# A change to a kernel

A Trainium2 kernel in raw Bass. Each change is traced through the code before it is run; then its result is given, and at the end why.

## The inputs

From the reference program:

~~~python
D_MODEL = 1024
BATCH = 1
SEQ = 1024
DEPTH = 1
GRID_W = 64
CTX_LEN = 256
D_MIX = D_MODEL
D_MLSTM = D_MIX // 2
D_CONV = D_MIX - D_MLSTM
M_HEADS = 4
V_DIM = D_MLSTM // M_HEADS
QK_DIM = V_DIM // 2
D_QK = M_HEADS * QK_DIM
N_GATES = 4 * M_HEADS
CHUNK = 128
CONV_WIDTH = 31
N_EXPERTS = 64
TOP_K = 8
D_EXPERT = D_MODEL // 4
D_SHARED = D_EXPERT
ROUTE_SCALE = 2.5
EXPERT_BLOCK = 128
EPS = 1e-6
IN_SPLITS = (D_QK, 2 * D_QK, 2 * D_QK + D_MLSTM, 2 * D_QK + 2 * D_MLSTM,
             2 * D_QK + 2 * D_MLSTM + N_GATES, 2 * D_QK + 2 * D_MLSTM + N_GATES + D_CONV)
D_IN = 2 * D_QK + 2 * D_MLSTM + N_GATES + 2 * D_CONV
CHUNK_2 = 64
LEFT_CHUNKS = 8
BAND = LEFT_CHUNKS + 1
ATTN_HEADS = 8
HEAD_DIM = 64
D_ATTN = ATTN_HEADS * HEAD_DIM
MAX_REL = 256
REL_FUTURE = CHUNK_2 - 1
N_REL = REL_FUTURE + MAX_REL + 1
D_SSM = D_MODEL // 2
SSM_GROUP = 16
SSM_GROUPS = D_SSM // SSM_GROUP
SSM_STATE = 64
STEP_MIN = 0.001
STEP_MAX = 0.1
N_BRANCH = 2
N_GROUPS = 4
TOP_K_2 = 2
def setup_inputs(seed=0):
    out = dict(first_inputs(seed))
    for name, value in second_inputs(seed + 1).items():
        if name != "x":
            out[name + "_2"] = value
    return out
def setup_inputs(seed=0):
    import zlib
    import numpy as np
    out = dict(_drawn_inputs(seed))
    spreads = {}
    factors = {'conv_ln_b': 2.819,
     'mix_norm_gain_2': 3.657,
     'b_gate_2': 8.0,
     'q_gain_2': 8.0,
     'k_gain_2': 5.985,
     'rel_bias_2': 5.44,
     'ssm_lambda_re_2': 64.0,
     'ssm_log_step_2': 18.887,
     'ssm_b_re_2': 31.728,
     'ssm_b_im_2': 24.624,
     'ssm_c_re_2': 28.848,
     'ssm_c_im_2': 24.952,
     'b_glu_2': 23.275,
     'group_bias_2': 46.705,
     'expert_bias_2': 33.413,
     'ssm_lambda_im_2': 6.289,
     'ffn_norm_gain_2': 4.721}
    for name, (base, spread) in spreads.items():
        noise = np.random.default_rng([zlib.crc32(name.encode()), seed]).standard_normal(out[name].shape)
        drawn = base * np.exp(spread * noise) if base else spread * noise
        out[name] = jnp.asarray(drawn.astype(out[name].dtype))
    for name, factor in factors.items():
        out[name] = (out[name] * factor).astype(out[name].dtype)
    return out
~~~

## The kernel

This version passes the check below. Parts that the changes do not touch are left out, as marked.

~~~python
import math
from contextlib import ExitStack
import concourse.bass as bass
from concourse import mybir
F32 = mybir.dt.float32
F32R = mybir.dt.float32r
I32 = mybir.dt.int32
ACT = mybir.ActivationFunctionType
ALU = mybir.AluOpType
AX_X = mybir.AxisListType.X
P = 128
D = 1024
KD = D // P
T = 1024
NT = T // P
CTX = 256
NC = CTX // P
EPS = 1e-6
NEG = -1.0e30
H1, DK, DV = 4, 64, 128
D_QK, D_V = H1 * DK, H1 * DV
C_QK, C_V, C_O, C_GT = 0, 2 * D_QK, 2 * D_QK + D_V, 2 * D_QK + 2 * D_V
N_GT = 4 * H1
C_GA = C_GT + N_GT
D_CONV = 512
C_GB = C_GA + D_CONV
KC = D_CONV // P
TAPS = 31
GRID = 64
ROWS = T // GRID
PAD = TAPS // 2
STEPS = NC + NT
# ... lines 33 to 35 left out
class Chain:
    def __init__(self, nc, name):
        self.sem, self.n = nc.alloc_semaphore(name), 0
    def then(self, ins):
        self.n += 1
        return ins.then_inc(self.sem, 1)
    def wait(self, eng):
        eng.wait_ge(self.sem, self.n)
# ... lines 44 to 48 left out
def setup(nc, A, out):
    s = State()
    s.nc, s.A, s.out = nc, A, out
    sb = lambda name, shape, dt=F32: nc.alloc_sbuf_tensor(name, shape, dt)
    s.psum = nc.alloc_psum_tensor("psum", [P, 8 * 512], F32)
    s.bank = [s.psum[:, i * 512:(i + 1) * 512] for i in range(8)]
    s.ident = sb("ident", [P, P])
    s.ones = sb("ones", [P, P])
# ... lines 57 to 65 left out
    with nc.sbuf_tensor("x_cut", [P, NT, D], F32) as s.x_cut:
        pass
    s.x = sb("x", [P, NT, D])
    with nc.sbuf_tensor("hT_cut", [P, KD, T], F32) as s.hT_cut:
        pass
    s.hT = sb("hT", [P, KD, T])
    s.x_sums = sb("x_sums", [P, NT])
    s.act_c = Chain(nc, "act_own")
# ... lines 74 to 80 left out
def sem(s, name):
    s.sems.append(s.nc.alloc_semaphore(name))
    return s.sems[-1]
# ... lines 84 to 89 left out
def stage_condition(s):
    nc, A = s.nc, s.A
    with nc.sbuf_tensor("v1", [P, P], F32) as v1, nc.sbuf_tensor("v2", [18, P], F32) as v2, \
            nc.sbuf_tensor("v3", [TAPS * KC, P], F32) as v3, \
            nc.sbuf_tensor("wada", [P, 2, KD, D], F32) as wada, \
            nc.sbuf_tensor("ada_rows", [66, D], F32) as rows:
# ... lines 96 to 106 left out
        with nc.Block() as block:
# ... lines 108 to 156 left out
            def _(act):
# ... lines 158 to 180 left out
                act.activation(section(rows, 1), section(s.psum, 1)[:, 4 * 512:6 * 512], ACT.Copy).then_inc(rows_moved, 1)
# ... lines 182 to 199 left out
class LaterSections:
    TILES, KH = 8, KD // 2
    def __init__(self, s, at, slots, products, part, gain_row):
        self.s, self.at, self.slots, self.products, self.part, self.gain_row = s, at, slots, products, part, gain_row
        self.product_ready, self.added = sem(s, "ada_product_ready"), sem(s, "ada_added")
# ... lines 205 to 207 left out
    def load(self, pool):
        A, s = self.s.A, self.s
        src = A["w_ada"][0].rearrange("(h k p) n -> h p k n", p=P, h=2)
        for h in range(2):
            c0 = (2 + 3 * h) * D
            pool.dma_start(s.gpost[:, h, :], A["b_ada"][0:1, c0:c0 + D].to_broadcast([P, D])).then_inc(self.rows_in, 16)
        n_gain = 0
        for q in range(2 * self.TILES):
# ... lines 216 to 221 left out
            if kh == 0 and (2 + j // 2) % 3 == 2:
# ... lines 223 to 225 left out
                pool.dma_start(self.gain_row[:, j % 2, :], A[name][0:1, (j % 2) * 512:(j % 2) * 512 + 512].to_broadcast([P, 512])).then_inc(self.gain_in[j % 2], 16)
# ... lines 227 to 229 left out
    def multiply(self, act, q):
# ... lines 231 to 233 left out
        for k in range(self.KH):
            n = self.KH * q + k
            if n >= 2:
                act.wait_ge(self.added, n - 1)
            act.activation(self.products[:, n % 2, :], self.slots[q % 2][:, k, :], ACT.Copy,
                           scale=s.cond[:, kh * self.KH + k, 0:1]).then_inc(self.product_ready, 1)
        act.wait_ge(self.product_ready, self.KH * (q + 1))
        act.sem_inc(self.ada_used, 1)
    def add(self, pool, q):
# ... lines 243 to 246 left out
        for k in range(self.KH):
            n = self.KH * q + k
            pool.wait_ge(self.product_ready, n + 1)
            if kh == 0 and k == 0:
                pool.tensor_copy(to, self.products[:, n % 2, :]).then_inc(self.added, 1)
            else:
                pool.wait_ge(self.added, n)
                pool.tensor_tensor(to, to, self.products[:, n % 2, :], ALU.add).then_inc(self.added, 1)
    def tensor(self, pe, j, bank):
        s = self.s
        pe.wait_ge(self.added, 2 * self.KH * (j + 1))
# ... lines 258 to 262 left out
    def finish(self, dve, j, bank):
# ... lines 264 to 278 left out
        dve.sem_inc(self.finished, 1)
def stage_norm(s, name, src, n_tiles, dst, gain, shift, loaded=None, rows_to=None, sums=None, keep=None, also=None):
    nc = s.nc
    G = min(4, n_tiles)
    with nc.sbuf_tensor(f"{name}_sq", [P, 2, D], F32) as sq, \
            nc.sbuf_tensor(f"{name}_xn", [P, n_tiles, D], F32) as xn, \
            nc.sbuf_tensor(f"{name}_ss", [P, n_tiles], F32) as ss, \
            nc.sbuf_tensor(f"{name}_rs", [P, n_tiles], F32) as rs:
        summed, inverted, rooted = sem(s, f"{name}_summed"), sem(s, f"{name}_inverted"), sem(s, f"{name}_rooted")
        normed, turned, moved_a, moved_v = (sem(s, f"{name}_{x}") for x in ("normed", "turned", "moved_a", "moved_v"))
        with nc.Block() as block:
# ... lines 290 to 321 left out
            def _(dve):
# ... lines 323 to 338 left out
                for i in range(0, KD * n_tiles // G, 2):
# ... lines 340 to 342 left out
                    if shift:
                        dve.tensor_scalar(to, of, gain(k), shift(k), ALU.mult, ALU.add).then_inc(moved_v, 1)
                    else:
                        dve.tensor_scalar(to, of, gain(k), None, ALU.mult).then_inc(moved_v, 1)
            @block.tensor
            def _(pe):
                for i in range(KD * n_tiles // G):
# ... lines 350 to 352 left out
                    if i >= 8:
                        pe.wait_ge((moved_v, moved_a)[i % 2], (i - 8) // 2 + 1)
# ... lines 355 to 358 left out
def project_plan():
    gab = lambda m, between=(): [("gb", m, 0), ("ga", m, 0), *between, ("gb", m, 1), ("ga", m, 1)]
    last = [entry for i, part in enumerate((("gb", 3, 0), ("ga", 3, 0), ("gb", 3, 1), ("ga", 3, 1))) for entry in (part, ("gate", i, 0))]
    v = lambda t0, t1: [(kind, t, 0) for t in range(t0, t1) for kind in ("v", "gt")]
    qk = [("qk", m, n) for n in range(3) for m in range(4) if n < 2 or m >= 2]
    plan = gab(0) + [None]
# ... lines 365 to 371 stand in the diff
    nc, A = s.nc, s.A
    plan = project_plan()
    by_act = ("kt", "gb")
    place = []
    count = {True: 0, False: 0}
# ... lines 377 to 393 stand in the diff
                nc.sbuf_tensor("ada_gain", [P, 2, 512], F32) as gain_row:
            at = [i for i, entry in enumerate(plan) if entry[0] == "ada"]
            slots = [s.x[:, t:t + 2, :].rearrange("p t (a n) -> p (t a) n", n=512) for t in (2, 4)]
            later = LaterSections(s, at, slots, s.x[:, 6, :].rearrange("p (a n) -> p a n", n=512), part, gain_row)
            later.tile_done = tile_done
            parts_at = {at[j] - lead: 2 * j + kh for j in range(len(at)) for kh, lead in ((0, 2), (1, 1))}
            @block.sync
# ... lines 401 to 407 stand in the diff
                weights.load(sp, 1, C_V, "v")
                sp.wait_ge(tile_done, gated[3] + 1)
                weights.load_gates(sp, 1)
                sp.wait_ge(tile_done, last_of["v"] + 1)
                weights.load(sp, 1, C_O, "o")
            @block.tensor
            def _(pe):
                for i, (kind, a, n) in enumerate(plan):
# ... lines 416 to 422 stand in the diff
                    if kind == "ada":
# ... lines 424 to 430 stand in the diff
                            last = pe.matmul(bank[:, 0:N_GT if kind == "gt" else 512], h[:, k], w[:, k],
                                             start=(k == 0), stop=(k == KD - 1))
                    elif kind == "kt":
                        if i == first["kt"]:
                            pe.wait_ge(moved_v, place[last_of["qk"]])
                        for m in range(2):
                            last = pe.transpose(bank[:, m * P:(m + 1) * P], s.qkT[:, 2 + m, a * P:(a + 1) * P], s.ident[:, :])
                    else:
                        width = CTX if n == 2 else 512
                        h = s.hcT if n == 2 else s.hT[:, :, n * 512:(n + 1) * 512]
                        if kind == "qk":
# ... lines 442 to 449 left out
            def _(dve):
                dve.wait_ge(biases_in, 64)
# ... lines 452 to 454 left out
                def taps(count):
                    nonlocal taps_done
                    for _ in range(min(count, TAPS * (n_sig // 2) - taps_done)):
# ... lines 458 to 460 left out
                        if tap == 0:
                            dve.wait_ge(moved_v, place[gated[2 * m + 1]])
# ... lines 463 to 467 left out
                for i, (kind, a, n) in enumerate(plan):
                    taps({"kt": 1, "gt": 1, "ada": 0, "gate": 0}.get(kind, 4))
# ... lines 470 to 473 left out
                    if kind == "ada":
                        later.finish(dve, a, bank)
                        dve.sem_inc(moved_v, 1)
                        continue
                    if kind == "gate":
                        gates.vector(dve, a, bank)
                        c.wait(dve)
                        dve.sem_inc(moved_v, 1)
                        continue
                    if kind == "qk":
                        width = CTX if n == 2 else 512
                        bias = s.vec[:, VEC["b_qk"] + a:VEC["b_qk"] + a + 1]
                        moved = dve.tensor_scalar(s.qkT[:, a, n * 512:n * 512 + width], bank[:, 0:width], bias,
                                                  DK ** -0.5 if a >= 2 else 1.0, ALU.add, ALU.mult)
                    elif kind == "v":
                        moved = dve.tensor_tensor(s.v_aug[:, a, :, 0:DV], bank[:, :].rearrange("p (h v) -> p h v", h=H1),
# ... lines 490 to 503 stand in the diff
                        taps(TAPS)
                        dve.wait_ge(sig_ready, n_sig + 1)
                        bias = s.vec[:, VEC["b_gab"] + a:VEC["b_gab"] + a + 1]
                        to = s.upad[:, n * ROWS // 2:(n + 1) * ROWS // 2, PAD:PAD + GRID]
                        moved = dve.scalar_tensor_tensor(to, bank[:, :].rearrange("p (r w) -> p r w", w=GRID), bias,
# ... lines 509 to 511 left out
                    moved.then_inc(moved_v, 1)
                    if i == last_of["gt"]:
                        dve.wait_ge(moved_v, place[i])
# ... lines 515 to 518 left out
            def _(act):
                n_sig = 0
                for i, (kind, a, n) in enumerate(plan):
                    if i in parts_at:
                        later.multiply(act, parts_at[i])
                    if i == last_of["gt"]:
# ... lines 525 to 533 stand in the diff
                    act.wait_ge(tile_done, i + 1)
                    if kind == "kt":
                        act.activation(s.k_tok[:, a, :], bank[:, 0:2 * P], ACT.Copy).then_inc(moved_a, 1)
                    else:
                        if n_sig >= 2:
                            act.wait_ge(moved_v, place[gated[n_sig - 2]])
                        bias = s.vec[:, VEC["b_gab"] + 4 + a:VEC["b_gab"] + 5 + a]
                        act.activation(sig[:, n_sig % 2, :], bank[:, :], ACT.Sigmoid, bias=bias).then_inc(moved_a, 1)
                        act.wait_ge(moved_a, place[i])
                        act.sem_inc(sig_ready, 1)
                        n_sig += 1
            @block.gpsimd
            def _(pool):
                c = s.pool_c
                c.then(pool.memset(s.v_aug[:, :, :, DV:DV + 1], 1.0))
                pool.memset(s.upad[:, :, :], 0.0).then_inc(pads_set, 1)
# ... lines 550 to 555 left out
class Gates:
# ... lines 557 to 567 left out
    def logs(self, dve):
# ... lines 569 to 574 left out
        c.wait(dve)
# ... lines 576 to 610 left out
    def vector(self, dve, step, bank):
# ... lines 612 to 622 left out
        elif step == 2:
# ... lines 624 to 637 left out
            c.wait(dve)
            dve.sem_inc(self.mt_ready, 1)
        else:
            c.link(dve, dve.tensor_copy(s.NMT[:, :], bank[0:NCOL, 0:P]))
class MixerWeights:
    AT = 196576
    def __init__(self, s):
        self.ring = s.nc.alloc_sbuf_tensor_at("w_ring", [P, 2, KD, 512], F32, offset=self.AT)
        self.w_in = s.A["w_in"][0].rearrange("(k p) n -> p k n", p=P)
        self.ready = {k: sem(s, f"w_{k}_in") for k in ("qk", "v", "gt", "o", "gab0", "gab1")}
    def load(self, sp, slot, c0, name, to=0, n=512):
        for k in range(0, KD, 4):
            sp.dma_start(self.ring[:, slot, k:k + 4, to:to + n], self.w_in[:, k:k + 4, c0:c0 + n]).then_inc(self.ready[name], 16)
# ... lines 651 to 660 left out
    s.mixer_weights = MixerWeights(s)
def mixer_inputs(s):
    nc = s.nc
    sb = lambda name, shape: s.mixer.enter_context(nc.sbuf_tensor(name, shape, F32))
    stage_norm(s, "norm_c", s.ctx_tok, NC, s.hcT, lambda k: s.mod[:, 1, k, 1:2], lambda k: s.mod[:, 0, k, 1:2], s.ctx_in, also=s.mixer_weights.load_first)
    stage_norm(s, "norm_x", s.x, NT, s.hT, lambda k: s.mod[:, 1, k, 0:1], lambda k: s.mod[:, 0, k, 0:1], s.x_in)
    s.gates = sb("gates", [P, STEPS, N_GT])
    s.qkT = sb("qkT", [P, 4, T + CTX])
    s.k_tok = sb("k_tok", [P, STEPS, D_QK])
    s.v_aug = sb("v_aug", [P, STEPS, H1, DV + 1])
    s.sig_o = s.x[:, NT // 2:NT, :].rearrange("p t (a n) -> p (t a) n", a=2)
    s.upad, s.y = sb("upad", [P, ROWS, GRID + 2 * PAD]), sb("conv_y", [P, KC, T])
    s.E, s.EM, s.MX, s.EI, s.EN, s.WS, s.EA = (sb(n, [P, STEPS, 2, H1]) for n in ("E", "EM", "MX", "EI", "EN", "WS", "EA"))
# ... lines 674 to 679 stand in the diff
    pairs = [(j, d, k) for j in range(STEPS) for d in range(2) for k in range(H1 // 2)]
    P0 = NC * H1
    PS = (STEPS - 1) * H1
    NV = len(pairs) - P0
    W = DV + 1
    s.h = s.x[:, 0:NT // 2, :].rearrange("p t (a n) -> p (t a) n", a=2)
# ... lines 686 to 692 stand in the diff
    lanes = lambda i: slice(i * DK, (i + 1) * DK)
    with ExitStack() as stack:
        sb = lambda n, shape: stack.enter_context(nc.sbuf_tensor(n, shape, F32))
        neg_mask, decay, pt = sb("neg_mask", [P, 2, P]), sb("decay", [P, 2, H1, P]), sb("pt", [P, 2, 2, P])
        wv, state, inter, hsum = (sb(n, [P, 2, 2, W]) for n in ("wv", "c_state", "inter", "hsum"))
        dn, EA2 = sb("dn", [P, 2, 2, 2]), sb("EA2", [P, STEPS, 2, H1 // 2])
        of_head, of_group, group_of = sb("of_head", [NCOL, H1]), sb("of_group", [NCOL, 2 * STEPS]), sb("group_of", [NCOL, 2 * STEPS])
        NM_high, NM_low = (sb(f"NM_{n}", [NCOL, P]) for n in ("high", "low"))
        NM4 = [sb(f"NM4_{n}", [NCOL, H1, P]) for n in ("high", "low")]
        R = lambda ap: ap.bitcast(F32R)
        masks_set, maxima_set, maxima_done, masked, exp_ready = (sem(s, f"m_{x}") for x in ("masks_set", "maxima_set", "maxima_done", "masked", "exp_ready"))
        scores_done, pt_ready, wv_ready, local_done, state_moved = (sem(s, f"m_{x}") for x in ("scores_done", "pt_ready", "wv_ready", "local_done", "state_moved"))
# ... lines 705 to 710 stand in the diff
        with nc.Block() as block:
            @block.gpsimd
            def _(pool):
                c = s.pool_c
                for p, (j, d, k) in enumerate(pairs[:PS]):
# ... lines 716 to 723 left out
                    for i in range(2):
                        h = 2 * k + i
                        pool.tensor_scalar(wv[:, p % 2, i, :], s.v_aug[:, tile_of(j, d), h, :], s.WS[:, j, d, h:h + 1],
                                           None, ALU.mult).then_inc(wv_ready, 1)
            @block.tensor
            def _(pe):
                def maxima(g):
                    for i in range(2):
                        last = pe.matmul(s.bank[6].rearrange("p (h n) -> p h n", h=H1), R(group_of[:, NC * 2 + g:NC * 2 + g + 1]).to_broadcast([NCOL, P]),
                                         R(NM4[i][:, :, :]), start=(i == 0), stop=(i == 1))
                    last.then_inc(maxima_done, 1)
                def scores(v):
                    j, d, k = pairs[P0 + v]
                    t0 = tile_of(j, d) * P
                    for i in range(2):
# ... lines 739 to 744 stand in the diff
                        last.then_inc(mean_done, 1)
                for p, (j, d, k) in enumerate(pairs):
                    v = p - P0
                    if v in (-4, -3):
                        n = v + 4
                        for m in range(KC):
                            pe.wait_ge(squared, n * KC + m + 1)
                            last = pe.matmul(s.bank[4 + n][:, :], s.ones[:, :], sqy[:, m, n * N:(n + 1) * N], start=(m == 0), stop=(m == KC - 1))
                        last.then_inc(var_done, 1)
                    if v == 0:
                        pe.wait_ge(centred, 2 * KC)
                    if v == 1:
                        pe.wait_ge(var_read, 2)
                    if v == -1:
                        pe.wait_ge(maxima_set, 1)
                        maxima(0)
                        scores(0)
                    if v >= 0:
                        t0, bank = tile_of(j, d) * P, out_banks(v)
                        if v >= 2:
                            pe.wait_ge(combined, v - 1)
                        pe.wait_ge(state_moved, p - H1 + 1)
                        for i in range(2):
                            pe.matmul(s.bank[bank + i][:, 256:256 + W], s.qkT[lanes(i), k, t0:t0 + P], state[lanes(i), d, k, :],
                                      start=True, stop=True)
                        pe.wait_ge(pt_ready, v + 1)
                        if v + 1 < NV:
                            scores(v + 1)
                        for i in range(2):
# ... lines 774 to 779 stand in the diff
                    if p < PS:
                        pe.wait_ge(wv_ready, 2 * (p + 1))
                        if p >= 1:
# ... lines 783 to 791 stand in the diff
                    j, d, _ = pairs[P0 + 2 * g]
                    act.wait_ge(masked, g + 1)
                    for h in range(H1):
                        one = decay[:, g % 2, h, :]
# ... lines 796 to 807 stand in the diff
                    if v >= 2:
                        act.wait_ge(combined, v - 1)
                    for i in range(2):
                        h = 2 * k + i
                        act.activation(inter[:, v % 2, i, :], s.bank[out_banks(v) + i][:, 256:256 + W], ACT.Copy,
# ... lines 813 to 815 left out
                    for t, h in ended[2 * r:2 * r + 2]:
                        act.wait_ge(state_moved, H1 * j)
                        s.act_c.wait(act)
                        square(t, h)
# ... lines 820 to 825 stand in the diff
                        s.act_c.wait(act)
                        square(t, h)
                s.act_c.wait(act)
            @block.vector
            def _(dve):
                c = s.dve_c
                heads = lambda i: s.EA[lanes(i), :, :, :].rearrange("p j d (k i) -> p (j d k) i", i=2)[:, :, i]
                unit = s.ident[0:NCOL, 0:NCOL]
                c.then(dve.memset(state[:, :, :, :], 0.0))
                for i in range(2):
                    c.then(dve.tensor_copy(EA2[lanes(i), :, :, :].rearrange("p j d k -> p (j d k)"), heads(i)))
# ... lines 837 to 844 left out
                c.wait(dve)
                dve.sem_inc(maxima_set, 1)
# ... lines 847 to 851 left out
                def mask(g):
# ... lines 853 to 855 left out
                    dve.wait_ge(maxima_done, g + 1)
                    dve.tensor_tensor(decay[:, g % 2, :, :], s.bank[6].rearrange("p (h n) -> p h n", h=H1),
                                      neg_mask[:, d:d + 1, :].to_broadcast([P, H1, P]), ALU.add).then_inc(masked, 1)
                def weights(v):
                    k = pairs[P0 + v][2]
                    dve.wait_ge(exp_ready, 2 * (v + 1))
                    dve.wait_ge(scores_done, v + 1)
                    if v >= 2:
                        dve.wait_ge(num_done, v - 1)
                    dve.tensor_tensor(pt[:, v % 2, :, :], both(0)[:, :, 0:P], decay[:, v // 2 % 2, 2 * k:2 * k + 2, :],
                                      ALU.mult).then_inc(pt_ready, 1)
                for p, (j, d, k) in enumerate(pairs):
                    v = p - P0
                    if v % 2 == 1 and 0 <= v + 1 < NV:
                        mask((v + 1) // 2)
                    if 0 <= v + 1 < NV:
                        weights(v + 1)
                    if v >= 0:
                        dve.wait_ge(inter_ready, 2 * (v + 1))
                        H, D2 = hsum[:, v % 2, :, :], dn[:, v % 2, :, :]
                        dve.tensor_tensor(H, both(out_banks(v))[:, :, 0:W], inter[:, v % 2, :, :], ALU.add).then_inc(combined, 1)
# ... lines 877 to 881 left out
                        t = tile_of(j, d)
                        first = j < (bwd_tile(t) if not d else t + NC)
                        for i in range(2):
                            h = 2 * k + i
                            to = s.h[:, t, h * DV:(h + 1) * DV]
                            if first:
                                c.then(dve.tensor_scalar(to, H[:, i, 0:DV], D2[:, i, 1:2], None, ALU.mult))
                            else:
                                c.then(dve.scalar_tensor_tensor(to, H[:, i, 0:DV], D2[:, i, 1:2], to, ALU.mult, ALU.add))
# ... lines 891 to 897 stand in the diff
                        dve.wait_ge(var_done, n + 1)
                        dve.tensor_scalar(s.rstd_y[:, n * N:(n + 1) * N], s.bank[4 + n][:, :], 1.0 / D_CONV, EPS,
                                          ALU.mult, ALU.add).then_inc(var_read, 1)
                    if INVERT <= v < INVERT + 2 * KC:
                        dve.wait_ge(var_read, 2)
                        dve.reciprocal(piece(v - INVERT), piece(v - INVERT)).then_inc(y_inv, 1)
                    if SCALE <= v < SCALE + 2 * KC:
# ... lines 905 to 908 left out
                c.wait(dve)
                dve.sem_inc(out_done, 1)
                dve.wait_ge(y_done, 2 * KC)
def stage_mix(s):
# ... lines 913 to 918 stand in the diff
    with nc.Block() as block:
        @block.tensor
        def _(pe):
            for u in range(NU):
                pe.wait_ge(h_ready, 2 * H1 * (u + 1))
                if u >= 2:
                    pe.wait_ge(moved_v, 2 * (u - 1))
# ... lines 926 to 932 left out
        def _(dve):
            c = s.dve_c
            hs = s.hs[:, :]
            def move(u):
                dve.wait_ge(turned, 2 * u + 1)
                for k in range(2):
                    dve.tensor_scalar(to_hT(u, k), half(u, k), gain(k), None, ALU.mult).then_inc(moved_v, 1)
            c.link(dve, dve.tensor_scalar(hs, hs, 1.0 / DV, EPS, ALU.mult, ALU.add))
# ... lines 941 to 946 stand in the diff
                                             s.sig_o[:, t, cols], ALU.mult, ALU.mult).then_inc(h_ready, 1)
                if t >= 3 and t % 2 == 1:
                    move(t // 2 - 1)
            move(NU - 1)
        @block.scalar
# ... lines 952 to 957 stand in the diff
                    g, b = VEC["conv_ln_g"] + m, VEC["conv_ln_b"] + m
                    s.act_c.then(act.activation(s.hT[:, KD // 2 + m, n * N:(n + 1) * N], s.y[:, m, n * N:(n + 1) * N], ACT.Silu,
                                                scale=s.vec[:, g:g + 1], bias=s.vec[:, b:b + 1]))
                act.wait_ge(turned, 2 * u + 2)
                for k in range(2, H1):
                    act.activation(to_hT(u, k), half(u, k), ACT.Copy, scale=gain(k)).then_inc(moved_a, 1)
class Post:
    def __init__(self, s, name, y, post, stack, loaded=None, x_back=None):
# ... lines 966 to 968 left out
        self.ss = stack.enter_context(s.nc.sbuf_tensor(f"{name}_pss", [P, NT], F32))
        self.summed, self.inverted, self.rooted, self.scaled, self.x_summed = (
            sem(s, f"{name}_p_{x}") for x in ("summed", "inverted", "rooted", "scaled", "x_summed"))
        self.added = [sem(s, f"{name}_p_added_{x}") for x in ("v", "p")]
# ... lines 973 to 977 left out
    def sum_x(self, act, t):
        act.wait_ge(self.added[t % 2], t // 2 + 1)
# ... lines 980 to 982 left out
    def add(self, eng, t):
# ... lines 984 to 989 left out
        eng.tensor_tensor(x, x, self.y[:, t % self.slots, :], ALU.add).then_inc(self.added[t % 2], 1)
# ... lines 991 to 1003 left out
class OutNorm:
    LAG = 2
    def __init__(self, s, name, stack, src_T, src_low, w_src, x_src, gain, shift, rows_to, keep, router, src_high=None, post=None, bias_src=None, y=None):
# ... lines 1007 to 1010 left out
        sb = lambda n, shape, dt=F32: stack.enter_context(nc.sbuf_tensor(f"{name}_{n}", shape, dt))
        with nc.sbuf_tensor(f"{name}_w_low", [P, KD, D], F32) as self.w_low:
# ... lines 1013 to 1025 left out
        self.b_in, self.x_in, self.w_cut, self.w_ready, self.src_cut = (new(x) for x in ("b_in", "x_in", "w_cut", "w_ready", "src_cut"))
        self.src_ready = [new(f"src_ready_{x}") for x in ("v", "p")]
        self.spread, self.gain_set, self.shift_set = (new(x) for x in ("spread", "gain_set", "shift_set"))
        self.done, self.moved, self.y_summed, self.y_inverted, self.y_rooted, self.y_scaled = (
            new(x) for x in ("done", "moved", "y_summed", "y_inverted", "y_rooted", "y_scaled"))
        self.added = [new(f"added_{x}") for x in ("v", "p")]
# ... lines 1032 to 1039 left out
    def wait_x(self, eng, t):
        if self.post is None:
            eng.wait_ge(self.moved, 2 * (t + 1))
        else:
            eng.wait_ge(self.added[t % 2], t // 2 + 1)
# ... lines 1045 to 1047 left out
    def sync(self, sp):
# ... lines 1049 to 1052 left out
        if self.bias_src is not None:
            sp.dma_start(self.b[:, :], self.bias_src.to_broadcast([P, D])).then_inc(self.b_in, 16)
# ... lines 1055 to 1099 left out
    def tensor(self, pe):
# ... lines 1101 to 1114 left out
        for t in range(2, NT + self.LAG + 1):
            if t < NT:
                for i in (2 * t, 2 * t + 1):
                    pe.wait_ge(self.moved, i - 3)
# ... lines 1119 to 1123 left out
    def scalar(self, act):
        s, R = self.s, self.R
        act.wait_ge(self.spread, len(self.columns))
        if self.shift:
            act.activation(self.whole(self.shift_row[:, :]), self.split(s.psum[:, 3072:4096]), ACT.Copy).then_inc(self.shift_set, 1)
        for k in range(KD):
            act.activation(R(self.src_high[:, k, :]), self.src_T[:, k, :], ACT.Copy).then_inc(self.src_cut, 1)
            if k % 2 == 1:
                act.wait_ge(self.w_in[k // 2], 16)
                act.activation(R(self.w_high[:, k - 1:k + 1, :]), self.w[:, k - 1:k + 1, :], ACT.Copy).then_inc(self.w_cut, 1)
        def sum_y(t):
            act.wait_ge(self.moved, 2 * (t + 1))
# ... lines 1136 to 1148 left out
        def move(t):
            for h in range(2):
                act.wait_ge(self.turned, 2 * t + h + 1)
                act.activation(s.hT[:, 4 * h:4 * h + 4, t * P:(t + 1) * P], s.bank[4 + h].rearrange("p (k q) -> p k q", k=4), ACT.Copy).then_inc(self.turned_moved, 1)
# ... lines 1153 to 1312 left out
        sb = lambda n, shape: stack.enter_context(self.s.nc.sbuf_tensor(n, shape, F32))
# ... lines 1314 to 1318 left out
        A = self.s.A
# ... lines 1320 to 1347 left out
        c.then(dve.match_replace(out=self.rest[:, t, :], in_to_replace=self.top[:, t, :], in_values=self.biased[:, t, :], imm_value=NEG))
# ... lines 1349 to 1368 left out
def stage_dispatch(s, mo, gate, mask, start, idx, row_w, side=None):
    nc = s.nc
    E, K, NB, name = mo.E, mo.K, mo.NB, mo.name
    with nc.sbuf_tensor(f"{name}_key", [P, NT, E], F32) as key, nc.sbuf_tensor(f"{name}_blocks", [P, E], F32) as blocks, \
            nc.sbuf_tensor(f"{name}_before", [P, NT + 1, E], F32) as before, nc.sbuf_tensor(f"{name}_ends", [P, E + 1], F32) as ends, \
            nc.sbuf_tensor(f"{name}_base", [P, E], F32) as base, nc.sbuf_tensor(f"{name}_keys", [P, NT, 8], F32) as keys, \
            nc.sbuf_tensor(f"{name}_dest", [P, NT, K], I32) as dest, nc.sbuf_tensor(f"{name}_pair", [P, NT, K, 3], F32) as pair, \
            nc.sbuf_tensor(f"{name}_hit", [P, E], F32) as hit, nc.sbuf_tensor(f"{name}_tok_i", [P, NT], I32) as tok_i, \
            nc.sbuf_tensor(f"{name}_empty_i", [P, P], I32) as empty_i, nc.sbuf_tensor(f"{name}_empty", [P, P, 3], F32) as empty, \
            nc.sbuf_tensor(f"{name}_back", [P, P, 3], F32) as back:
# ... lines 1379 to 1462 left out
def stage_experts(s, mo, start, idx, row_w):
# ... lines 1464 to 1467 left out
    with ExitStack() as stack:
        sb = lambda n, shape, dt=F32: stack.enter_context(nc.sbuf_tensor(f"{name}_{n}", shape, dt))
# ... lines 1470 to 1483 left out
        added = sem(s, f"{name}_added")
# ... lines 1485 to 1699 left out
        self.w_in, self.gu_done, self.silu_ready, self.hid_ready, self.down_done, self.moved = (
            sem(s, f"sh_{x}") for x in ("w_in", "gu_done", "silu_ready", "hid_ready", "down_done", "moved"))
# ... lines 1702 to 1706 left out
        A = self.s.A
# ... lines 1708 to 1759 left out
    nc, A = s.nc, s.A
# ... lines 1761 to 1811 left out
GRP, SG, SP_ = 32, 16, 64
GG = GRP // 2
# ... lines 1814 to 1847 left out
class SsmParameters:
# ... lines 1849 to 1851 left out
        sb = lambda name, shape: stack.enter_context(s.nc.sbuf_tensor(name, shape, F32))
# ... lines 1853 to 1871 left out
        self.ins, self.b_in, self.c_in, self.inputs_ready = (sem(s, f"s_{x}") for x in ("ins", "b_in", "c_in", "inputs_ready"))
# ... lines 1873 to 1896 left out
    def tables(self, pool, tmp):
# ... lines 1898 to 1900 left out
        for d in range(L2 + 1):
            pr, pi = wide(self.PW[:, 0, d, :], SG), wide(self.PW[:, 1, d, :], SG)
            cr, ci = self.CT[:, 0], self.CT[:, 1]
            t0, t1 = part(0, GG, SG), part(1, GG, SG)
# ... lines 1905 to 1919 left out
        A = self.s.A
# ... lines 1921 to 2023 left out
def stage_qkv(s, qT, kT, v_tok, q_tok, k_tok, bias, ssm):
    nc, A = s.nc, s.A
    w_src = A["w_in_2"][0].rearrange("(k p) n -> p k n", p=P)
    toks = (q_tok, k_tok, v_tok)
    with nc.sbuf_tensor("w2_ring", [P, 2, KD, 512], F32) as ring, nc.sbuf_tensor("qk_ss", [P, 2, NT * H2], F32) as ss:
        w_ready = [sem(s, f"a_w{i}") for i in range(3)]
        done, copied_v, copied_a, squared, inverted, rooted = (sem(s, f"a_{x}") for x in ("done", "copied_v", "copied_a", "squared", "inverted", "rooted"))
        normed, turned, moved_v, moved_a = (sem(s, f"a_{x}") for x in ("normed", "turned", "moved_v", "moved_a"))
# ... lines 2032 to 2128 left out
class Attention:
# ... lines 2130 to 2132 left out
        sb = lambda name, shape: stack.enter_context(s.nc.sbuf_tensor(name, shape, F32))
# ... lines 2134 to 2138 left out
        self.turned_a, self.turned_v, self.moved_a, self.moved_v = (sem(s, f"t_{x}") for x in ("turned_a", "turned_v", "moved_a", "moved_v"))
# ... lines 2140 to 2148 left out
    def score(self, pe, p):
# ... lines 2150 to 2153 left out
        for a in range(0, n, 512):
            w = min(512, n - a)
            for h in range(2):
                lanes = slice(h * HD, h * HD + HD)
# ... lines 2158 to 2310 left out
def attention2(s, yT, ssm):
    nc = s.nc
    s.gain_q_set = sem(s, "gain_q_set")
    with ExitStack() as ctx:
        sb = lambda name, shape: ctx.enter_context(nc.sbuf_tensor(name, shape, F32))
# ... lines 2316 to 2318 left out
        k_tok = s.x[:, NT // 2:NT, :].rearrange("p t (a n) -> p (t a) n", a=2)
# ... lines 2320 to 2328 left out
def stage_ssm(s, t, yT):
    nc, A = s.nc, s.A
# ... lines 2331 to 2359 left out
    with nc.Block() as block:
# ... lines 2361 to 2391 left out
        def _(pe):
            for i in range(0, GRP // 2, 4):
                for a in range(4):
                    for two in range(2):
                        x = i + a + two * GG
                        g = bank_group(x)
                        lanes = slice(two * SP_, two * SP_ + SP_)
# ... lines 2399 to 2440 left out
            def outputs(m):
                pe.wait_ge(within_moved, m + 5)
                pe.wait_ge(sp_ready, m // 2 + 1)
                for a in range(4):
                    for r in range(2):
                        for two in range(2):
                            x = 4 * m + a + two * GG
                            g = bank_group(x)
                            lanes = slice(two * SP_, two * SP_ + SP_)
# ... lines 2450 to 2568 left out
        sb = lambda name, shape: ctx.enter_context(nc.sbuf_tensor(name, shape, F32))
# ... lines 2570 to 2574 left out
def stage_branches(s, yaT, ysT, mT):
    nc, A = s.nc, s.A
    with nc.sbuf_tensor("h_high", [P, KD, T], F32) as h_high, nc.sbuf_tensor("gw_high", [P, 2, KD, 2, P], F32) as w_high, \
            nc.sbuf_tensor("wb_ring", [P, 2, KD, P], F32) as wb, \
            nc.sbuf_tensor("branch_sig", [P, 2, 2, 512], F32) as sig, nc.sbuf_tensor("branch_tmp", [P, 2, 512], F32) as tmp:
# ... lines 2580 to 2671 left out
        sb = lambda n, shape: stack.enter_context(self.s.nc.sbuf_tensor(n, shape, F32))
# ... lines 2673 to 2678 left out
        A, w, b, NL, w_in = self.s.A, self.w, self.b, self.NL, self.w_in
# ... lines 2680 to 2748 left out
    nc, A = s.nc, s.A
# ... lines 2750 to 2764 left out
def block2(s):
    nc, A = s.nc, s.A
# ... lines 2767 to 2769 left out
    with ExitStack() as merged:
# ... lines 2771 to 2775 left out
        with nc.sbuf_tensor("mT_cut", [P, KD, T], F32) as mT_cut:
# ... lines 2777 to 2808 left out
~~~

## The check

Each version is built for the chip and then run in the instruction-level simulator with its race detector on. The run must end, and the outputs must be finite and agree with the reference within bounds. A version can fail by a data race, a semaphore race, a deadlock, NaN or inf, wrong values, a read of memory that it has not written, or a refusal by the build. The simulator fills memory that was never written with NaN and refuses most reads of bytes that still belong to an earlier tile.

## Change 1, to the kernel above

~~~diff
--- before.py
+++ after.py
@@ -365,7 +365,7 @@
     for i in range(0, 8, 2):
         plan += qk[i:i + 2] + [None]
     plan += qk[8:] + gab(1, [None]) + v(0, 1) + [None] + v(1, 3) + [None] + v(3, STEPS // 2) + gab(2) + v(STEPS // 2, STEPS) + last
-    plan += [("o", t, 0) for t in range(NT)] + [("kt", t, 0) for t in range(STEPS)]
+    plan += [("kt", t, 0) for t in range(STEPS)]
     places = [i for i, entry in enumerate(plan) if entry is None]
     return [entry or ("ada", places.index(i), 0) for i, entry in enumerate(plan)]
 def stage_project(s):
@@ -377,17 +377,17 @@
     for kind, _, _ in plan:
         count[kind in by_act] += 1
         place.append(count[kind in by_act])
-    first = {kind: min(i for i, p in enumerate(plan) if p[0] == kind) for kind in ("qk", "v", "kt", "gt", "o", "ga", "gb")}
-    last_of = {kind: max(i for i, p in enumerate(plan) if p[0] == kind) for kind in ("qk", "v", "kt", "gt", "o", "ga", "gb")}
+    first = {kind: min(i for i, p in enumerate(plan) if p[0] == kind) for kind in ("qk", "v", "kt", "gt", "ga", "gb")}
+    last_of = {kind: max(i for i, p in enumerate(plan) if p[0] == kind) for kind in ("qk", "v", "kt", "gt", "ga", "gb")}
     gated = [i for i, entry in enumerate(plan) if entry[0] == "ga"]
     with nc.sbuf_tensor("b_gt", [P, 2, N_GT], F32) as b_gt:
         weights, ring, w_ready = s.mixer_weights, s.mixer_weights.ring, s.mixer_weights.ready
         w_in = A["w_in"][0].rearrange("(k p) n -> p k n", p=P)
         biases_in = sem(s, "biases_in")
         tile_done, moved_v, moved_a = sem(s, "proj_tile_done"), sem(s, "proj_moved_v"), sem(s, "proj_moved_a")
-        o_added, sig_ready, pads_set = sem(s, "o_added"), sem(s, "sig_ready"), sem(s, "pads_set")
+        sig_ready, pads_set = sem(s, "sig_ready"), sem(s, "pads_set")
         gates = Gates(s)
-        b_v, b_o = s.x[:, 0, 0:512], s.x[:, 0, 512:1024]
+        b_v = s.x[:, 0, 0:512]
         sig = s.x[:, 1, :].rearrange("p (b n) -> p b n", b=2)
         with nc.Block() as block, nc.sbuf_tensor("w_gt", [P, KD, N_GT], F32) as w_gt, \
                 nc.sbuf_tensor("ada_part", [P, 2, 512], F32) as part, \
@@ -401,7 +401,7 @@
             def _(sp):
                 sp.dma_start(w_gt[:, :, :], w_in[:, :, C_GT:C_GT + N_GT]).then_inc(w_ready["gt"], 16)
                 sp.dma_start(b_v, A["b_in"][0:1, C_V:C_V + 512].to_broadcast([P, 512])).then_inc(biases_in, 16)
-                sp.dma_start(b_o, A["b_in"][0:1, C_O:C_O + 512].to_broadcast([P, 512])).then_inc(biases_in, 16)
+                sp.dma_start(s.b_o[:, :], A["b_in"][0:1, C_O:C_O + 512]).then_inc(biases_in, 16)
                 sp.dma_start(b_gt[:, 0, :], A["b_in"][0:1, C_GT:C_GT + N_GT].to_broadcast([P, N_GT])).then_inc(biases_in, 16)
                 sp.dma_start(b_gt[:, 1, :], A["b_gate"].rearrange("a b h -> a (b h)").to_broadcast([P, N_GT])).then_inc(biases_in, 16)
                 sp.wait_ge(tile_done, last_of["qk"] + 1)
@@ -416,7 +416,7 @@
                     bank = s.bank[i % 8]
                     if i >= 8:
                         pe.wait_ge(moved_a if plan[i - 8][0] in by_act else moved_v, place[i - 8])
-                    if kind in ("qk", "v", "gt", "o") and i == first[kind]:
+                    if kind in ("qk", "v", "gt") and i == first[kind]:
                         pe.wait_ge(w_ready[kind], 16 if kind == "gt" else 32)
                     if (kind, n) == ("gb", 0) and a in (0, 2):
                         pe.wait_ge(w_ready[f"gab{a // 2}"], 64)
@@ -424,7 +424,7 @@
                         last = later.tensor(pe, a, bank)
                     elif kind == "gate":
                         last = gates.tensor(pe, a, bank)
-                    elif kind in ("v", "gt", "o"):
+                    elif kind in ("v", "gt"):
                         h = s.hcT[:, :, (a - NT) * P:(a - NT + 1) * P] if a >= NT else s.hT[:, :, a * P:(a + 1) * P]
                         w = w_gt[:, :, :] if kind == "gt" else ring[:, 1]
                         for k in range(KD):
@@ -490,14 +490,6 @@
                                                   b_v.rearrange("p (h v) -> p h v", h=H1), ALU.add)
                     elif kind == "gt":
                         moved = dve.tensor_tensor(s.gates[:, a, :], bank[:, 0:N_GT], b_gt[:, 0, :], ALU.add)
-                    elif kind == "o":
-                        if i == first["o"]:
-                            dve.wait_ge(later.added, 2 * later.KH * later.TILES)
-                        c.then(dve.tensor_tensor(s.sig_o[:, a, :], bank[:, :], b_o, ALU.add))
-                        c.wait(dve)
-                        moved = dve.sem_inc(moved_v, 1)
-                        dve.sem_inc(o_added, 1)
-                        continue
                     else:
                         if n_sig == 0:
                             dve.wait_ge(pads_set, 1)
@@ -525,9 +517,6 @@
                         gates.scalar_logs(act)
                     if (kind, a) == ("gate", 3):
                         gates.scalar_exps(act)
-                    if kind == "o":
-                        act.wait_ge(o_added, a + 1)
-                        s.act_c.then(act.activation(s.sig_o[:, a, :], s.sig_o[:, a, :], ACT.Sigmoid))
                     if kind not in by_act:
                         continue
                     bank = s.bank[i % 8]
@@ -674,6 +663,7 @@
     s.M = sb("M", [P, STEPS + 1, 2, H1])
     s.NMT = sb("NMT", [NCOL, P])
     s.hs = sb("hs", [P, NT * H1])
+    s.b_o = sb("b_o", [1, 512])
     stage_project(s)
 def stage_mlstm(s):
     nc = s.nc
@@ -686,7 +676,9 @@
     tile_of = lambda j, d: bwd_tile(j) if d else fwd_tile(j)
     finished = lambda j: [t for t in range(NT) if max(t + NC, STEPS - 1 - t) == j]
     N, INVERT, SCALE = 512, 0, 2 * KC + 4
-    sqy = s.hT[:, 0:KC, :]
+    sqy = s.x[:, NT // 2:NT, :]
+    w_o = s.mixer_weights.ring[:, 1]
+    local = s.bank[1][:, 256:256 + W]
     s.rstd_y = s.hcT.rearrange("p k c -> p (k c)")[:, 1024:1024 + T]
     halves = [(n, m) for n in range(2) for m in range(KC)]
     piece = lambda i: s.rstd_y[:, i * P:(i + 1) * P]
@@ -705,6 +697,7 @@
         num_done, inter_ready, combined = (sem(s, f"m_{x}") for x in ("num_done", "inter_ready", "combined"))
         mean_done, centred, squared, var_done, var_read = (sem(s, f"y_{x}") for x in ("mean_done", "centred", "squared", "var_done", "var_read"))
         y_inv, y_root, y_done, out_done = (sem(s, f"y_{x}") for x in ("inv", "root", "done", "out_done"))
+        o_done, o_moved = sem(s, "m_o_done"), sem(s, "m_o_moved")
         sq = sb("m_sq", [P, P])
         both = lambda first: s.psum[:, first * 512:(first + 2) * 512].rearrange("p (i n) -> p i n", i=2)
         out_banks = lambda v: 2 + 2 * (v % 2)
@@ -739,6 +732,17 @@
                         last = pe.matmul(s.bank[i][:, 0:P], s.qkT[lanes(i), 2 + k, t0:t0 + P], s.qkT[lanes(i), k, t0:t0 + P],
                                          start=True, stop=True)
                     last.then_inc(scores_done, 1)
+                def gate_product(i):
+                    t, k = divmod(i, KD)
+                    if k == 0:
+                        if t == 0:
+                            pe.wait_ge(s.mixer_weights.ready["o"], 32)
+                        else:
+                            pe.wait_ge(o_moved, t)
+                        pe.matmul(s.bank[7][:, :], s.ones[0:1, :], s.b_o[:, :], start=True, stop=False)
+                    last = pe.matmul(s.bank[7][:, :], s.hT[:, k, t * P:(t + 1) * P], w_o[:, k], start=False, stop=(k == KD - 1))
+                    if k == KD - 1:
+                        last.then_inc(o_done, 1)
                 for n, m in halves:
                     last = pe.matmul(s.bank[2 + n][:, :], s.ones[:, :], s.y[:, m, n * N:(n + 1) * N], start=(m == 0), stop=(m == KC - 1))
                     if m == KC - 1:
@@ -774,6 +778,7 @@
                             last = pe.matmul(s.bank[bank + i][:, 0:W], pt[:, v % 2, i, :], s.v_aug[:, tile_of(j, d), 2 * k + i, :],
                                              start=True, stop=True)
                         last.then_inc(num_done, 1)
+                        gate_product(2 * v)
                         if v % 2 == 0 and v + 2 < NV:
                             pe.wait_ge(masked, v // 2 + 1)
                             maxima(v // 2 + 1)
@@ -783,9 +788,11 @@
                             pe.wait_ge(state_moved, p)
                         for i in range(2):
                             h = 2 * k + i
-                            last = pe.matmul(s.bank[7][lanes(i), 0:W], s.k_tok[:, tile_of(j, d), h * DK:(h + 1) * DK],
+                            last = pe.matmul(local[lanes(i), :], s.k_tok[:, tile_of(j, d), h * DK:(h + 1) * DK],
                                              wv[:, p % 2, i, :], start=True, stop=True)
                         last.then_inc(local_done, 1)
+                    if v >= 0:
+                        gate_product(2 * v + 1)
             @block.scalar
             def _(act):
                 def exps(g):
@@ -796,12 +803,17 @@
                         act.activation(one, one, ACT.Exp, bias=s.E[:, j, d, h:h + 1]).then_inc(exp_ready, 1)
                 def square(t, h):
                     s.act_c.then(act.activation(sq[:, :], s.h[:, t, h * DV:(h + 1) * DV], ACT.Square, accum_out=s.hs[:, t * H1 + h:t * H1 + h + 1]))
+                def move_gate(t):
+                    act.wait_ge(o_done, t + 1)
+                    act.activation(s.sig_o[:, t, :], s.bank[7], ACT.Copy).then_inc(o_moved, 1)
                 for i, (n, m) in enumerate(halves):
                     act.wait_ge(centred, i + 1)
                     act.activation(sqy[:, m, n * N:(n + 1) * N], s.y[:, m, n * N:(n + 1) * N], ACT.Square).then_inc(squared, 1)
                 exps(0)
                 for v in range(NV):
                     j, d, k = pairs[P0 + v]
+                    if v % 4 == 0 and v:
+                        move_gate(v // 4 - 1)
                     if v % 2 == 1 and v + 1 < NV:
                         exps(v // 2 + 1)
                     act.wait_ge(num_done, v + 1)
@@ -820,6 +832,7 @@
                     if v == SCALE - 2:
                         act.wait_ge(y_inv, 2 * KC)
                         act.activation(s.rstd_y, s.rstd_y, ACT.Sqrt).then_inc(y_root, 1)
+                move_gate(NT - 1)
                 act.wait_ge(out_done, 1)
                 for t in finished(STEPS - 1):
                     for h in range(H1):
@@ -891,7 +904,7 @@
                     if p < PS:
                         dve.wait_ge(local_done, p + 1)
                         C = state[:, d, k, :]
-                        dve.scalar_tensor_tensor(C, C, EA2[:, j, d, k:k + 1], s.bank[7][:, 0:W],
+                        dve.scalar_tensor_tensor(C, C, EA2[:, j, d, k:k + 1], local,
                                                  ALU.mult, ALU.add).then_inc(state_moved, 1)
                     if v in (-2, -1):
                         n = v + 2
@@ -913,6 +926,7 @@
     nc = s.nc
     N, NU = 512, NT // 2
     h_inv, h_root, h_ready, turned, moved_v, moved_a = (sem(s, f"x_{x}") for x in ("h_inv", "h_root", "h_ready", "turned", "moved_v", "moved_a"))
+    sig_ready = sem(s, "x_sig_ready")
     half = lambda u, k: s.bank[4 + 2 * (u % 2) + k // 2][:, (k % 2) * 2 * P:(k % 2 + 1) * 2 * P]
     to_hT = lambda u, k: s.hT[:, k, u * 2 * P:(u + 1) * 2 * P]
     gain = lambda k: s.vec[:, VEC["norm_g"] + k:VEC["norm_g"] + k + 1]
@@ -941,6 +955,7 @@
             dve.reciprocal(hs, hs).then_inc(h_inv, 1)
             dve.wait_ge(h_root, 1)
             for t in range(NT):
+                dve.wait_ge(sig_ready, t + 1)
                 for h in range(H1):
                     cols = slice(h * DV, (h + 1) * DV)
                     dve.scalar_tensor_tensor(s.h[:, t, cols], s.h[:, t, cols], s.hs[:, t * H1 + h:t * H1 + h + 1],
@@ -952,6 +967,8 @@
         def _(act):
             act.wait_ge(h_inv, 1)
             act.activation(s.hs[:, :], s.hs[:, :], ACT.Sqrt).then_inc(h_root, 1)
+            for t in range(NT):
+                act.activation(s.sig_o[:, t, :], s.sig_o[:, t, :], ACT.Sigmoid).then_inc(sig_ready, 1)
             for u in range(NU):
                 for i in (2 * u, 2 * u + 1):
                     n, m = divmod(i, KC)
~~~

### Trace

1. The hunks in order.
- Plan: the eight ("o", t, 0) entries leave `project_plan`. The "kt" entries move up.
- `first`, `last_of`: "o" dropped. `o_added` dropped. `b_o` leaves s.x[:, 0].
- sp: the bias goes to `s.b_o` [1, 512] by an unreplicated DMA on `biases_in`.
- Projection PE, DVE and ACT: "o" branches removed, and with them the waits on `later.added` and `o_added`.
- `s.b_o`: 2048 bytes, in the mixer stack.
- mlstm: `sqy` moves from s.hT to s.x[:, 4:8]. `w_o` is ring slot 1. `local` is bank 1, columns 256:385. New `o_done`, `o_moved`.
- PE: `gate_product` on bank 7, called twice per v. The local product moves from bank 7 to bank 1.
- ACT: `move_gate` copies bank 7 to `sig_o`.
- DVE: the state update reads `local`.
- mix: ACT applies Sigmoid with `sig_ready`; DVE waits for it.

2. Projection. Is "o" still indexed anywhere printed? sp keeps `weights.load(sp, 1, C_O, "o")`, which uses only the name in `ready`, and that keeps "o". Four DMAs still raise `biases_in`, 4 × 16 = 64, matching `dve.wait_ge(biases_in, 64)`. The "kt" `place` values are ACT counts, and "o" was counted under DVE, so `place` is recomputed consistently. The removed `later.added` wait guarded s.x rows that the "o" tiles overwrote; those writes are gone from this stage. Closed.

3. `s.b_o` is allocated before `stage_project(s)` is called, and is filled inside that block before DVE passes its 64. PE reads it one stage later. The matmul `s.ones[0:1, :]` with `s.b_o[:, :]` contracts over K=1 and gives [128, 512], exactly one bank in fp32. The operands are SBUF and the output PSUM, so they are legal. The space total cannot be formed, because setup lines are left out.

4. Gate product counts. pairs has 10 × 2 × 2 = 40 entries, P0 = 8, NV = 32. Indices 2v and 2v+1 run 0..63, so t = i // 8 runs 0..7. At v=3 index 7 raises `o_done` to 1. At v=4 ACT runs `move_gate(0)`, which waits for 1 and raises `o_moved` to 1. PE's index 8 at v=4 waits `o_moved` ≥ 1. At v=28 ACT moves t=6, and PE index 56 waits for 7. After the loop `move_gate(7)` waits for `o_done` 8, raised at v=31. Could this be circular? ACT's move at v=4 needs PE through v=3, and PE through v=3 needs ACT only through earlier trips (`exps`, `inter`). No cycle appears. Bank 7 accumulates start on the bias, then eight k, and holds no other group now. The `o_moved` wait also separates ACT's bank 7 read from PE's next write.

5. `sqy` against `sig_o`. sqy[:, m, n*512] is the same bytes as sig_o[:, 2m+n]. ACT's first `sig_o` write is at v=4 after `o_done` ≥ 1. PE read `sqy` at v=-4 and -3, before that matmul; the Trainium skill (TensorE page) states that matmuls start and complete in program order, so the reads are over. `w_o` is waited for with `ready["o"]` ≥ 32, two DMAs of 16. s.hT is no longer written by the squares, so the gate product reads the normalized input. Closed.

6. Bank 1 now has two users. Scores: `s.bank[i][:, 0:P]` for i in 0, 1, written by PE and read by DVE through `both(0)[:, :, 0:P]`. Local: columns 256:385 of bank 1, written by PE on both lane halves and read by DVE in `scalar_tensor_tensor(C, C, EA2..., local, ...)`. The byte ranges are disjoint, but the partitions and the bank are shared. The PSUM page of the Trainium skill says that two engines on one bank and quadrant at once collide even at disjoint columns, and that guarding goes by bank. So which waits separate PE and DVE on bank 1?

7. First direction: a score write beside the state's read. Take v=-1, p=7. PE in p=6 issues local(6) and raises `local_done` to 7. In p=7, PE waits `maxima_set` ≥ 1, then runs `maxima(0)` and `scores(0)`, writing bank 1. `maxima_set` is raised by DVE before its pair loop. DVE's read of local(6) follows `local_done` ≥ 7 and raises `state_moved` to 7; PE's `state_moved` ≥ p wait comes only later in p=7, in the `p < PS` part. Nothing printed orders scores(0) against DVE's read of local(6). Before the change local lay in bank 7, so no such pairing existed.

8. A middle trip, v=10, p=18. PE waits `combined` ≥ 9, `state_moved` ≥ 15 and `pt_ready` ≥ 11, then `scores(11)` writes bank 1. DVE in p=17 runs `weights(10)` (pt_ready 11) first and reads local(17) afterwards, raising `state_moved` to 18. Passing `pt_ready` 11 does not cover that read, and 15 is three short of it. The pair is again unordered.

9. Other direction. PE's local(18) waits `wv_ready` and `state_moved` ≥ 18. DVE's next trip, p=18, runs `weights(11)` after `scores_done` ≥ 12, reading banks 0 and 1. PE raised `scores_done` 12 before local(18) and does not wait for `pt_ready` 12 before writing local(18). So DVE's read of bank 1 and PE's local write can run together. With p < 36 this repeats through most of the loop.

10. Does the code elsewhere rely on the bank being whole? `inter` sits in columns 256:385 beside the numerators, but there ACT waits `num_done`, DVE waits `inter_ready`, and PE waits `combined`: each engine passes the bank on. Bank 1 has no such handover.

11. Mix stage: DVE's `sig_ready` ≥ t+1 precedes its read of sig_o[:, t], and ACT needs only `h_inv` before its sigmoids, raised before DVE's waits. ACT's Sqrt signals `h_root` ahead of them. No cycle.

12. Weighing: counts, deadlock and gate arithmetic hold. The local product in bank 1 shares a bank with the scores without any semaphore between PE and DVE in two places, starting at v=-1, whatever the schedule. The forecast is a PSUM bank conflict reported as a race; unprinted space is a smaller risk.

Verdict before the run: it fails with a data race (chance of passing: 6 in 100).

### Result

The version failed with a data race.

~~~text
PsumBankConflict: PSUM bank conflict (core 0): DVE READ(psum) and the earlier PE WRITE(psum) both use PSUM bank 1, partitions 0-31, and nothing orders them: the earlier instruction is PE instruction #572 and engine DVE is only synchronized with PE instructions through #568.
Prior Instruction I-2128 :  PE Matmult out=[dt.float32@psum_set+512:[[4096, 128], [1, 128]]] in=[dt.float32@qkT_set+327680:[[5120, 64], [1, 128]], dt.float32@qkT_set+330240:[[5120, 64], [1, 128]]] start_tensor_calc=True stop_tensor_calc=True tile_size=(64, 128) tile_position=(64, 0)  update:S[m_scores_done]++1
Current Instruction I-3034 : DVE TensorScalarPtr wait:S[m_local_done]>=7 out=[dt.float32@c_state_set+258:[[516, 128], [1, 129]]] in=[dt.float32@c_state_set+258:[[516, 128], [1, 129]], dt.float32@EA2_set+6:[[40, 128], [1, 1]], dt.float32@psum_set+768:[[4096, 128], [1, 129]]] op0=AluOpType.mult reverse0=False op1=AluOpType.add reverse1=False apply_transpose=False is_tensor_scalar_addr=False is_scalar_tensor_tensor=True is_tensor_tensor_scan=False negate_second_output=False  update:S[m_state_moved]++1
~~~

## Trying a fix

Step 7 found it: the message's PE matmul at psum+512 is the bank 1 score of `scores(0)`, and the DVE read at psum+768, waiting for `m_local_done` ≥ 7, is the state update of trip 6. Steps 8 and 9 give the later trips and the opposite direction.

~~~diff
--- before.py
+++ after.py
@@ -762,4 +762,5 @@
                     if v == -1:
                         pe.wait_ge(maxima_set, 1)
+                        pe.wait_ge(state_moved, p)
                         maxima(0)
                         scores(0)
@@ -768,5 +769,5 @@
                         if v >= 2:
                             pe.wait_ge(combined, v - 1)
-                        pe.wait_ge(state_moved, p - H1 + 1)
+                        pe.wait_ge(state_moved, min(p, PS))
                         for i in range(2):
                             pe.matmul(s.bank[bank + i][:, 256:256 + W], s.qkT[lanes(i), k, t0:t0 + P], state[lanes(i), d, k, :],
@@ -785,4 +786,6 @@
                     if p < PS:
                         pe.wait_ge(wv_ready, 2 * (p + 1))
+                        if v >= -1:
+                            pe.wait_ge(pt_ready, v + 2)
                         if p >= 1:
                             pe.wait_ge(state_moved, p)
~~~

Each score write now follows DVE's read of local(p-1), and each local write follows `weights(v + 1)`. `min(p, PS)` stops at 36, the last state count. `weights(v + 1)` comes before DVE's wait for local(p), and its exps, mask and scores need only earlier PE work, so no cycle is seen. The remaining risk is a fault further on that the conflict hid, such as the overlay of ring slot 1 or left-out lines. Chance of passing: 79 in 100.

The patched version passed the check.

The pass confirms that bank 1 is now ordered both ways in the simulator; the patched version was not run on a chip. The patch cures the fault and keeps the change. It gives up two overlaps: scores beside the previous trip's state update, and local(p) beside `weights(v + 1)`. `min(p, PS)` also holds back the state products; a wait directly before `scores(v + 1)` would spare those. No run tested a hunk alone.

## Why change 1 failed

The rule is the one that step 6 takes from the Trainium skill's PSUM page, and the message agrees with it: two engines in one bank and quadrant need an order between them even at disjoint columns. That page gives an error and wrong data on trn2 when the accesses overlap. Before the change the local product had bank 7, apart from the scores in banks 0 and 1. A chip run: not run.

The trace in hindsight. Step 7 decided it, and the steps 8 and 9 hold when recounted: in step 8, 18 − 4 + 1 = 15, three short of 18. Step 9's direction is not in the message; the patched version orders it with the wait on `pt_ready`, though no run showed it as a fault by itself. The space total, left open in step 3, was no obstacle: the failing version reached the simulator. The pass supports the gate counts of step 4 and the bias read of step 3 in the simulator; those lines are unchanged in the patched version.

To carry over. When a PSUM result moves into free columns of a bank that another product uses, list every pair of accesses that two different engines among PE, ACT and DVE make to that bank in a shared quadrant, reads included, and find what orders each pair, in both directions where they repeat in a loop. Disjoint columns do not separate two engines within one bank and quadrant.
